# A change to a kernel

A Trainium2 kernel in Tile for eight cores. Each change is traced through the code before it is run; then its result is given, and at the end why.

## The inputs

From the reference program:

~~~python
D_MODEL = 1024
BATCH = 1
SEQ = 512
DEPTH = 1
HEAD_DIM = 64
BRANCH_WIDTH = D_MODEL // 2
N_BRANCHES = 4
Q_BLOCK = 128
FOX_HEADS = BRANCH_WIDTH // HEAD_DIM
LRU_BLOCKS = 8
LRU_BLOCK_DIM = BRANCH_WIDTH // LRU_BLOCKS
CONV_WIDTH = 4
LRU_C = 8.0
NSA_HEADS = BRANCH_WIDTH // HEAD_DIM
NSA_KV_HEADS = 2
NSA_GROUP = NSA_HEADS // NSA_KV_HEADS
NSA_KV_WIDTH = NSA_KV_HEADS * HEAD_DIM
CMP_BLOCK = 32
CMP_STRIDE = 16
CMP_HIDDEN = 2 * HEAD_DIM
SLC_BLOCK = 64
SLC_TOPK = 16
SLC_LOCAL = 2
SLC_FORCE_SCORE = 1e6
WINDOW = 512
SG_CHUNK = 128
SG_GROUPS = 8
SG_GROUP_DIM = BRANCH_WIDTH // SG_GROUPS
NORM_EPS = 1e-6
NEG_INF = -1e30
kernel_name = "hybrid_fox_rglru_nsa_sgmlp_block"
~~~

The reference program's inputs, by name, type and shape, before any split over the cores:

~~~text
x: bfloat16 [1, 512, 1024]
norm_g: bfloat16 [1, 1024]
w_in: bfloat16 [1, 1024, 10528]
b_forget: bfloat16 [1, 8]
qn_a: bfloat16 [1, 64]
kn_a: bfloat16 [1, 64]
conv_w: bfloat16 [1, 4, 512]
conv_b: bfloat16 [1, 512]
w_rg_a: bfloat16 [1, 8, 64, 64]
b_rg_a: bfloat16 [1, 512]
w_rg_x: bfloat16 [1, 8, 64, 64]
b_rg_x: bfloat16 [1, 512]
lru_lambda: bfloat16 [1, 512]
qn_c: bfloat16 [1, 64]
kn_c: bfloat16 [1, 64]
cmp_pos: bfloat16 [1, 32, 64]
cmp_k_w1: bfloat16 [1, 2048, 128]
cmp_k_w2: bfloat16 [1, 128, 64]
cmp_v_w1: bfloat16 [1, 2048, 128]
cmp_v_w2: bfloat16 [1, 128, 64]
ln_v_g: bfloat16 [1, 512]
w_spatial: bfloat16 [1, 8, 128, 128]
b_spatial: bfloat16 [1, 8, 128]
w_branch: bfloat16 [1, 4, 512, 1024]
w_out: bfloat16 [1, 1024, 1024]
~~~

## The kernel

This version passes the check below.

~~~python
from concourse import mybir, bass
G = [list(range(8))]
ALL = ("core_a", "core_b", "hbm")
BF = mybir.dt.bfloat16
F32 = mybir.dt.float32
ACT = mybir.ActivationFunctionType
OP = mybir.AluOpType
AX = mybir.AxisListType
EPS = 1e-6
NEG = -1e30
C = dict(qa=0, ka=512, va=1024, fa=1536, ga=1544, xb=2056, gb=2568, qc=3080, kcc=3592, vcc=3720,
         ksc=3848, vsc=3976, kwc=4104, vwc=4232, gate=4360, gc=4384, ud=4896, vd=5408, gd=5920, mg=6432)
def input_shard_spec():
    return {
        "b_forget": (None, ALL),
        "conv_w": (None, None, ALL),
        "conv_b": (None, ALL),
        "w_rg_a": (None, ALL, None, None),
        "b_rg_a": (None, ALL),
        "w_rg_x": (None, ALL, None, None),
        "b_rg_x": (None, ALL),
        "lru_lambda": (None, ALL),
        "ln_v_g": (None, ALL),
        "w_spatial": (None, ALL, None, None),
        "b_spatial": (None, ALL, None),
        "w_branch": (None, None, None, ALL),
    }
def kernel(tc, ins, outs):
    nc = tc.nc
    out = outs[0]
    act = nc.scalar.activation
    V, P, PE = nc.vector, nc.gpsimd, nc.tensor
    LNEXP, EXPTANH, GELU = "natural_log_exp_and_others", "exp_and_others", "gelu_and_others"
    from contextlib import ExitStack
    with ExitStack() as es:
        ET = mybir.EngineType
        first = tc.manual_schedule(engines={ET.Activation, ET.DVE, ET.Pool, ET.PE})
        first.__enter__()
        pool = es.enter_context(tc.sbuf_pool(name="sb", bufs=1))
        rot = es.enter_context(tc.sbuf_pool(name="rot", bufs=2))
        zp = es.enter_context(tc.psum_pool(name="zp", bufs=3))
        sp = es.enter_context(tc.psum_pool(name="sp", bufs=2))
        tp = es.enter_context(tc.psum_pool(name="tp", bufs=2))
        yp = es.enter_context(tc.psum_pool(name="yp", bufs=1))
        def T(shape, dt, name):
            return pool.tile(shape, dt, name=name)
        def Z(name="z"):
            return zp.tile([128, 512], F32, name="z")
        aset = nc.scalar.preload_act_table_set
        xs = T([128, 4, 1024], BF, "xs")
        xv = ins["x"][0].rearrange("(t p) d -> p t d", p=128)
        aset(LNEXP)
        gR = T([8, 128], BF, "gR")
        nc.sync.dma_start(out=gR[:], in_=ins["norm_g"][0].rearrange("(k d) -> k d", d=128))
        for t in range(4):
            nc.sync.dma_start(out=xs[:, t, :], in_=xv[:, t, :])
        pid = nc.sync.partition_id()
        grp = pid // 4
        wv = ins["w_in"][0].rearrange("(k p) c -> p k c", p=128)
        def seg(tile, off, name, idx=None):
            base = C[name]
            src = wv[:, :, base:base + 512] if idx is None else wv[:, :, base:base + 128]
            i = pid if idx is None else idx
            nc.sync.dma_start(out=tile[:, :, off:off + 64], in_=src[:, :, bass.ds(i * 64, 64)])
        wA = T([128, 8, 128], BF, "wA"); seg(wA, 0, "qa"); seg(wA, 64, "qc")
        wB = T([128, 8, 128], BF, "wB"); seg(wB, 0, "ka"); seg(wB, 64, "ud")
        wS = T([128, 8, 384], BF, "wS")
        for o, nm in enumerate(("ksc", "kwc", "kcc", "vcc", "vsc", "vwc")):
            seg(wS, 64 * o, nm, idx=grp)
        wE = T([128, 8, 64], BF, "wE"); seg(wE, 0, "xb")
        wK = T([128, 8, 132], BF, "wK"); seg(wK, 0, "va"); seg(wK, 64, "vd")
        wg32 = T([128, 8, 32], BF, "wg32")
        nc.sync.dma_start(out=wg32[:, :, 0:8], in_=wv[:, :, C["fa"]:C["fa"] + 8])
        nc.sync.dma_start(out=wg32[:, :, 8:32], in_=wv[:, :, C["gate"]:C["gate"] + 24])
        q4 = pid % 4
        wD = T([128, 8, 128], BF, "wD"); seg(wD, 0, "gb"); seg(wD, 64, "gd")
        w1 = T([128, 8, 128], BF, "w1")
        for h, w in enumerate(("cmp_k_w1", "cmp_v_w1")):
            nc.sync.dma_start(out=w1[64 * h:64 * h + 64], in_=ins[w][0].rearrange("(s d) h -> d s h", d=64)[:, bass.ds(q4 * 8, 8), :])
        posT = T([128, 8], BF, "posT")
        for h in range(2):
            nc.sync.dma_start(out=posT[64 * h:64 * h + 64, :], in_=ins["cmp_pos"][0].rearrange("s d -> d s")[:, bass.ds(q4 * 8, 8)])
        wC = T([128, 8, 128], BF, "wC"); seg(wC, 0, "ga"); seg(wC, 64, "gc")
        wM = []
        for n in range(4):
            t = T([128, 8, 128], BF, f"wM{n}")
            b = C["mg"] + n * 1024
            nc.sync.dma_start(out=t[:], in_=wv[:, :, b:b + 1024][:, :, bass.ds(pid * 128, 128)])
            wM.append(t)
        wb = T([128, 4, 4, 128], BF, "wb")
        nc.sync.dma_start(out=wb[:].rearrange("p n j c -> p n (j c)"),
                          in_=ins["w_branch"][0].rearrange("n (p j) c -> p n (j c)", j=4))
        half = pid % 2
        wo = T([128, 8, 512], BF, "wo")
        wov = ins["w_out"][0].rearrange("(k p) c -> p k c", p=128)
        nc.sync.dma_start(out=wo[:], in_=wov[:, :, bass.ds(half * 512, 512)])
        xsl = T([128, 512], BF, "xsl")
        nc.sync.dma_start(out=xsl[:], in_=ins["x"][0][bass.ds((pid // 2) * 128, 128), bass.ds(half * 512, 512)])
        ones1 = T([1, 128], BF, "ones1")
        V.memset(ones1[:], 1.0)
        zer = T([128, 512], BF, "zer")
        V.memset(zer[:], 0.0)
        ident = T([128, 128], BF, "ident")
        P.memset(ident[:], 1.0)
        P.affine_select(out=ident[:], in_=ident[:], pattern=[[-1, 128]], compare_op=OP.is_equal, fill=0.0,
                        base=0, channel_multiplier=1)
        c_eps = T([128, 1], F32, "c_eps")
        V.memset(c_eps[:], EPS)
        c_one = T([128, 1], F32, "c_one")
        V.memset(c_one[:], 1.0)
        c_tiny = T([128, 1], F32, "c_tiny")
        V.memset(c_tiny[:], 1e-35)
        ones3 = T([3, 128], BF, "ones3")
        V.memset(ones3[:], 1.0)
        bones = T([128, 128], BF, "bones")
        P.memset(bones[:], 0.0)
        P.memset(bones[0:64, 0:64], 1.0 / 64)
        P.memset(bones[64:128, 64:128], 1.0 / 64)
        col = lambda ap: ap.rearrange("(p o) -> p o", o=1)
        ld = P.dma_start
        g4 = T([128, 3], BF, "g4")
        ld(out=g4[0:64, 1:2], in_=col(ins["kn_a"][0]))
        ld(out=g4[64:128, 1:2], in_=col(ins["kn_c"][0]))
        ld(out=g4[0:64, 2:3], in_=col(ins["kn_c"][0]))
        ld(out=g4[64:128, 2:3], in_=col(ins["kn_c"][0]))
        ld(out=g4[0:64, 0:1], in_=col(ins["qn_a"][0]))
        ld(out=g4[64:128, 0:1], in_=col(ins["qn_c"][0]))
        gain = T([128, 3], F32, "gain")
        warm = zp.tile([128, 512], F32, name="z")
        for i in range(4):
            PE.matmul(warm[:], lhsT=zer[:, 0:128], rhs=zer[:], start=True, stop=True)
        for i in range(3):
            PE.matmul(warm[:], lhsT=zer[:, 0:128], rhs=zer[:], start=True, stop=True)
        gp = sp.tile([128, 8], BF, name="s")
        PE.transpose(gp[:], gR[:], ident[0:8, 0:8])
        gT = T([128, 8], BF, "gT")
        V.tensor_copy(gT[:], gp[:])
        gTf = T([128, 8], F32, "gTf")
        V.tensor_copy(gTf[:], gp[:])
        xnT = T([128, 8, 512], BF, "xnT")
        ss = T([128, 4], F32, "ss")
        rs = T([128, 4], F32, "rs")
        xn = T([128, 4, 1024], BF, "xn")
        sq = T([128, 4, 1024], BF, "sq")
        zB, zA = warm, Z()
        def ss_act(t):
            act(sq[:, t, :], xs[:, t, :], ACT.Square, accum_out=ss[:, t:t + 1])
        def ss_dve(t):
            V.scalar_tensor_tensor(out=sq[:, t, :], in0=xs[:, t, :], scalar=1.0, in1=xs[:, t, :], op0=OP.mult, op1=OP.mult,
                                   accum_out=ss[:, t:t + 1])
        def rstd(a, b):
            act(rs[:, a:b], ss[:, a:b], ACT.Ln, scale=1.0 / 1024, bias=c_eps[:])
            act(rs[:, a:b], rs[:, a:b], ACT.Exp, scale=-0.5)
        def scale(t):
            V.tensor_scalar_mul(xn[:, t, :], xs[:, t, :], rs[:, t:t + 1])
        def warmup(n, m=128):
            for _ in range(n):
                PE.matmul(dummy[:, 0:m], lhsT=zer[:, 0:128], rhs=zer[:, 0:m], start=True, stop=True)
        xps = {}
        def trans(t):
            xp = tp.tile([128, 8, 128], BF, name="pT")
            for k in range(8):
                PE.transpose(xp[:, k, :], xn[:, t, k * 128:(k + 1) * 128], ident[:])
            xps[t] = xp
        def xcopy(t):
            V.tensor_tensor(out=xnT[:, :, t * 128:(t + 1) * 128], in0=xps[t][:], in1=gT[:].unsqueeze(2).to_broadcast([128, 8, 128]),
                            op=OP.mult)
        def baf(t):
            for ps, w, lo in ((zA, wA, 0), (zB, wB, 0)):
                for k in range(8):
                    PE.matmul(ps[lo:, 128 * t:128 * t + 128], lhsT=w[:, k, :], rhs=xnT[:, k, 128 * t:128 * t + 128],
                              start=(k == 0), stop=(k == 7), skip_group_check=True)
        dummy = sp.tile([128, 512], F32, name="s")
        def xcopy_act(t, ks):
            for k in ks:
                act(xnT[:, k, t * 128:(t + 1) * 128], xps[t][:, k, :], ACT.Copy, scale=gTf[:, k:k + 1])
        ss_act(0)
        rstd(0, 1)
        scale(0)
        ss_dve(2)
        ss_act(1)
        rstd(1, 2)
        warmup(8)
        trans(0)
        scale(1)
        xcopy(0)
        warmup(8)
        trans(1)
        baf(0)
        ss_act(3)
        rstd(2, 4)
        xcopy_act(1, range(8))
        scale(2)
        trans(2)
        scale(3)
        xcopy(2)
        baf(1)
        trans(3)
        baf(2)
        xcopy(3)
        baf(3)
        V.tensor_scalar_mul(gain[:, 0:1], g4[:, 0:1], 0.125)
        V.tensor_copy(gain[:, 1:3], g4[:, 1:3])
        first.__exit__(None, None, None)
        es.enter_context(tc.manual_schedule(engines={ET.Activation, ET.PE, ET.DVE, ET.Pool}))
        maskn = T([128, 128], BF, "maskn")
        P.memset(maskn[:], 0.0)
        P.affine_select(out=maskn[:], in_=maskn[:], pattern=[[-1, 128]], compare_op=OP.is_ge, fill=NEG,
                        base=0, channel_multiplier=1)
        tri = T([128, 512], BF, "tri")
        P.memset(tri[:], 1.0)
        P.affine_select(out=tri[:], in_=tri[:], pattern=[[1, 512]], compare_op=OP.is_ge, fill=0.0,
                        base=0, channel_multiplier=-1)
        bfg = T([128, 1], BF, "bfg")
        ld(out=bfg[:], in_=ins["b_forget"][0:1, 0:1].broadcast_to([128, 1]))
        lam = T([64, 1], BF, "lam")
        ld(out=lam[:], in_=col(ins["lru_lambda"][0]))
        cw = T([64, 5], BF, "cw")
        ld(out=cw[:, 0:4], in_=ins["conv_w"][0].rearrange("j c -> c j"))
        ld(out=cw[:, 4:5], in_=col(ins["conv_b"][0]))
        brg = T([128, 1], BF, "brg")
        ld(out=brg[0:64, :], in_=col(ins["b_rg_a"][0]))
        ld(out=brg[64:128, :], in_=col(ins["b_rg_x"][0]))
        wrg = T([64, 128], BF, "wrg")
        ld(out=wrg[:, 0:64], in_=ins["w_rg_a"][0, 0])
        ld(out=wrg[:, 64:128], in_=ins["w_rg_x"][0, 0])
        w2 = T([128, 128], BF, "w2")
        ld(out=w2[:, 0:64], in_=ins["cmp_k_w2"][0])
        ld(out=w2[:, 64:128], in_=ins["cmp_v_w2"][0])
        wsp = T([128, 128], BF, "wsp")
        ld(out=wsp[:], in_=ins["w_spatial"][0, 0])
        bsp = T([1, 128], BF, "bsp")
        ld(out=bsp[:], in_=ins["b_spatial"][0, 0:1, :])
        lng = T([128, 64], BF, "lng")
        ld(out=lng[:], in_=ins["ln_v_g"][0:1, :].broadcast_to([128, 64]))
        onesr = T([1, 64], BF, "onesr")
        V.memset(onesr[:], 1.0)
        rowm = T([3, 1], F32, "rowm")
        P.memset(rowm[:], 0.0)
        P.affine_select(out=rowm[:], in_=rowm[:], pattern=[[0, 1]], compare_op=OP.not_equal, fill=-1.0,
                        base=-1, channel_multiplier=1)
        cm01 = T([128, 4, 32], F32, "cm01")
        P.memset(cm01[:], 1.0)
        P.affine_select(out=cm01[:], in_=cm01[:], pattern=[[128, 4], [-16, 32]], compare_op=OP.is_ge, fill=0.0,
                        base=-31, channel_multiplier=1)
        cmneg = T([128, 4, 32], F32, "cmneg")
        P.memset(cmneg[:], 0.0)
        P.affine_select(out=cmneg[:], in_=cmneg[:], pattern=[[128, 4], [-16, 32]], compare_op=OP.is_ge, fill=NEG,
                        base=-31, channel_multiplier=1)
        def ztile(w, ps=None):
            ps = Z() if ps is None else ps
            for k in range(8):
                PE.matmul(ps[:], lhsT=w[:, k, :], rhs=xnT[:, k, :], start=(k == 0), stop=(k == 7))
            return ps
        def qk0(ps, lo):
            s2 = rot.tile([128, 512], BF, name="s2", bufs=3)
            act(s2[lo:], ps[lo:], ACT.Square)
            return s2
        def qk1(ps, lo, s2):
            pm = tp.tile([128, 512], F32, name="pT")
            PE.matmul(pm[lo:], lhsT=bones[lo:, lo:], rhs=s2[lo:], start=True, stop=True)
            return ps, pm
        def qk2(z, gi, lo, dst):
            ps, pm = z
            rr = rot.tile([128, 512], F32, name="rr")
            act(rr[lo:], pm[lo:], ACT.Ln, bias=c_eps[lo:])
            act(rr[lo:], rr[lo:], ACT.Exp, scale=-0.5)
            V.scalar_tensor_tensor(out=dst[lo:, :], in0=ps[lo:, :], scalar=gain[lo:, gi:gi + 1], in1=rr[lo:, :],
                                   op0=OP.mult, op1=OP.mult)
        kT = T([128, 512], BF, "kT")
        qT = T([128, 512], BF, "qT")
        pidv = nc.vector.partition_id()
        q4v = pidv % 4
        pidp = nc.gpsimd.partition_id()
        vdz = T([128, 4, 64], F32, "vdz")
        fg = T([128, 4, 4], F32, "fg")
        V.tensor_copy(wK[:, :, 128:132],
                      wg32[:].rearrange("p k (s h) -> p k s h", h=8)[:, :, :, bass.ds(pidv, 1)].rearrange("p k s o -> p k (s o)"))
        xbp = T([64, 515], BF, "xbp")
        V.memset(xbp[:, 0:3], 0.0)
        zgs = T([128, 33 * 16], BF, "zgs")
        V.memset(zgs[:, 512:528], 0.0)
        kcT = T([128, 32], BF, "kcT")
        V.memset(kcT[:], 0.0)
        lk = T([64, 4], F32, "lk")
        cwf = T([64, 5], F32, "cwf")
        bh = T([128, 1], F32, "bh")
        cd = T([64, 4, 64], BF, "cd")
        own = T([128, 8, 128], BF, "own")
        P.tensor_copy(own[:], xnT[:, :, bass.ds(pidp % 4 * 128, 128)])
        zS = sp.tile([128, 512], F32, name="s")
        s1 = qk0(zA, 0)
        for c in range(2):
            for k in range(8):
                PE.matmul(zS[:, 128 * c:128 * c + 128], lhsT=wS[:, k, 128 * c:128 * c + 128], rhs=own[:, k, :],
                          start=(k == 0), stop=(k == 7), skip_group_check=True)
        for k in range(8):
            PE.matmul(zS[:, 256:384], lhsT=own[:, k, :], rhs=wS[:, k, 256:384], start=(k == 0), stop=(k == 7), skip_group_check=True)
        sS = T([128, 128], BF, "sS")
        act(sS[:], zS[:, 0:128], ACT.Square)
        s2b = rot.tile([128, 512], BF, name="s2", bufs=3)
        act(s2b[0:64], zB[0:64], ACT.Square)
        kvm = T([128, 384], BF, "kvm")
        V.tensor_copy(kvm[:, 128:384], zS[:, 128:384])
        pmS = sp.tile([128, 512], F32, name="s")
        PE.matmul(pmS[:, 0:128], lhsT=bones[:], rhs=sS[:], start=True, stop=True)
        z1 = qk1(zA, 0, s1)
        pmB = tp.tile([128, 512], F32, name="pT")
        PE.matmul(pmB[0:64], lhsT=bones[0:64, 0:64], rhs=s2b[0:64], start=True, stop=True)
        rS = T([128, 128], F32, "rS")
        act(rS[:], pmS[:, 0:128], ACT.Ln, bias=c_eps[:])
        act(rS[:], rS[:], ACT.Exp, scale=-0.5)
        V.scalar_tensor_tensor(out=kvm[:, 0:128], in0=zS[:, 0:128], scalar=gain[:, 2:3], in1=rS[:], op0=OP.mult, op1=OP.mult)
        kvall = T([128, 8, 384], BF, "kvall")
        with tc.collective(replica_groups=G, shared_outs=[kvall[:]], sems=1) as cc:
            cc.remote_dma_broadcast_einops(kvall[:], kvm[:], remote_sem=cc.sems[0], repeat="R p f -> S p R f")
            cc.wait_inc(cc.sems[0], 16, acquire=[kvall[:]])
        zE = Z()
        for k in range(8):
            PE.matmul(zE[0:64, :], lhsT=wE[:, k, :], rhs=xnT[:, k, :], start=(k == 0), stop=(k == 7))
        qk2(z1, 0, 0, qT)
        q2T = T([64, 512], BF, "q2T")
        P.tensor_copy(q2T[:], qT[64:128, :])
        rB = rot.tile([128, 512], F32, name="rr")
        act(rB[0:64], pmB[0:64], ACT.Ln, bias=c_eps[0:64])
        act(rB[0:64], rB[0:64], ACT.Exp, scale=-0.5)
        V.tensor_copy(xbp[:, 3:515], zE[0:64, :])
        V.scalar_tensor_tensor(out=kT[0:64, :], in0=zB[0:64, :], scalar=gain[0:64, 1:2], in1=rB[0:64, :], op0=OP.mult, op1=OP.mult)
        V.tensor_scalar_mul(lk[:, 0:1], lam[:], -1.0)
        V.tensor_tensor(out=lk[:, 1:2], in0=lk[:, 0:1], in1=lam[:], op=OP.min)
        V.tensor_copy(cwf[:], cw[:])
        V.tensor_scalar_mul(bh[:], brg[:], 0.5)
        for j in range(4):
            P.tensor_scalar_mul(cd[:, j, :], ident[0:64, 0:64], cwf[:, j:j + 1])
        act(lk[:, 1:2], lk[:, 1:2], ACT.Exp)
        act(lk[:, 1:2], lk[:, 1:2], ACT.Ln, bias=c_one[0:64, :])
        V.scalar_tensor_tensor(out=lk[:, 2:3], in0=lk[:, 0:1], scalar=0.0, in1=lk[:, 1:2], op0=OP.max, op1=OP.add)
        V.tensor_scalar_mul(lk[:, 3:4], lk[:, 2:3], -4.0)
        aset(GELU)
        gu = T([128, 512], BF, "gu")
        act(gu[64:128, :], zB[64:128, :], ACT.Gelu)
        vat = T([128, 4, 64], BF, "vat")
        kb = []
        for h in range(2):
            ps = sp.tile([128, 512], F32, name="s")
            kb.append(ps)
            for t in (2 * h, 2 * h + 1):
                for k in range(8):
                    PE.matmul(ps[:, 132 * (t % 2):132 * (t % 2) + 132], lhsT=xnT[:, k, t * 128:(t + 1) * 128], rhs=wK[:, k, :],
                              start=(k == 0), stop=(k == 7), skip_group_check=True)
            if h == 0:
                cvp = tp.tile([128, 512], F32, name="pT")
                for j in range(4):
                    PE.matmul(cvp[0:64, :], lhsT=cd[:, j, :], rhs=xbp[:, j:j + 512], start=(j == 0), stop=(j == 3))
                xc = T([64, 512], BF, "xc")
                V.tensor_scalar_add(xc[:], cvp[0:64, :], cwf[:, 4:5])
            pv_ = ps[:, 0:264].rearrange("p (t c) -> p t c", t=2)
            V.tensor_copy(vat[:, 2 * h:2 * h + 2, :], pv_[:, :, 0:64])
            V.tensor_copy(vdz[:, 2 * h:2 * h + 2, :], pv_[:, :, 64:128])
            V.tensor_copy(fg[:, 2 * h:2 * h + 2, :], pv_[:, :, 128:132])
        pr = tp.tile([128, 512], F32, name="pT")
        PE.matmul(pr[:], lhsT=wrg[:], rhs=xc[:], start=True, stop=True)
        thr = T([64, 512], F32, "thr")
        thi = T([64, 512], BF, "thi")
        act(thr[:], pr[0:64, :], ACT.Tanh, scale=0.5, bias=bh[0:64, :])
        gv = T([128, 4, 64], F32, "gv")
        act(gv[:], vdz[:], ACT.Gelu)
        gt = T([128, 4, 3], F32, "gt")
        act(gt[:], fg[:, :, 1:4], ACT.Tanh, scale=0.5)
        act(thi[:], pr[64:128, :], ACT.Tanh, scale=0.5, bias=bh[64:128, :])
        tl = T([64, 512], F32, "tl")
        act(tl[:], thr[:], ACT.Tanh, scale=lk[:, 3:4], bias=lk[:, 3:4])
        bst = T([128, 4, 6], F32, "bst")
        for t in range(4):
            V.bn_stats(out=bst[:, t, :], in_=gv[:, t, :])
        bsta = T([128, 8, 24], F32, "bsta")
        with tc.collective(replica_groups=G, shared_outs=[bsta[:]], sems=1) as cc:
            cc.remote_dma_broadcast_einops(bsta[:], bst[:].rearrange("p t s -> p (t s)"), remote_sem=cc.sems[0], repeat="R p f -> S p R f")
            cc.wait_inc(cc.sems[0], 16, acquire=[bsta[:]])
        xf = T([128, 4], F32, "xf")
        V.tensor_scalar_add(xf[:], fg[:, :, 0], bfg[:])
        nx = T([128, 4], F32, "nx")
        V.scalar_tensor_tensor(out=nx[:], in0=xf[:], scalar=-1.0, in1=xf[:], op0=OP.mult, op1=OP.min)
        V.tensor_scalar(gt[:], gt[:], 1.0, 0.5, OP.add, OP.mult)
        def silu_a(w):
            ps = ztile(w)
            th = rot.tile([128, 512], F32, name="th")
            act(th[:], ps[:], ACT.Tanh, scale=0.5)
            return ps, th
        def silu_b(z, name):
            o = T([128, 512], BF, name)
            V.scalar_tensor_tensor(out=o[:], in0=z[1][:], scalar=1.0, in1=z[0][:], op0=OP.add, op1=OP.mult)
            return o
        zD = silu_a(wD)
        ksw = T([128, 4, 128], BF, "ksw")
        vsw = T([128, 4, 128], BF, "vsw")
        mine = kvall[:, bass.ds((pidv // 4) * 4, 4), :]
        V.tensor_copy(zgs[:, 0:512].rearrange("p (r f) -> p r f", r=4), mine[:, :, 128:256])
        tb = T([128, 8, 31], BF, "tb")
        V.tensor_tensor(out=tb[:], in0=zgs[:, bass.ds(q4v * 8, 496)].rearrange("p (j s) -> p s j", s=16)[:, 0:8, :],
                        in1=posT[:].unsqueeze(2).to_broadcast([128, 8, 31]), op=OP.add)
        V.tensor_copy(ksw[:], mine[:, :, 0:128])
        V.scalar_tensor_tensor(out=thi[:], in0=thi[:], scalar=1.0, in1=xc[:], op0=OP.add, op1=OP.mult)
        hk, hv = sp.tile([128, 512], F32, name="s"), sp.tile([128, 512], F32, name="s")
        for s in range(8):
            for (h, a) in ((hk, 0), (hv, 64)):
                PE.matmul(h[:, 0:31], lhsT=w1[a:a + 64, s, :], rhs=tb[a:a + 64, s, :], start=(s == 0), stop=(s == 7))
        hpart = T([128, 2, 31], F32, "hpart")
        V.tensor_copy(hpart[:, 0, :], hk[:, 0:31])
        V.tensor_copy(hpart[:, 1, :], hv[:, 0:31])
        hall = T([128, 8, 62], F32, "hall")
        with tc.collective(replica_groups=G, shared_outs=[hall[:]], sems=1) as cc:
            cc.remote_dma_broadcast_einops(hall[:], hpart[:].rearrange("p a j -> p (a j)"), remote_sem=cc.sems[0], repeat="R p f -> S p R f")
            cc.wait_inc(cc.sems[0], 16, acquire=[hall[:]])
        V.tensor_copy(vsw[:], mine[:, :, 256:384])
        sD = silu_b(zD, "sD")
        gd2 = T([128, 512], BF, "gd2")
        P.tensor_mul(gd2[64:128, :], gu[64:128, :], sD[64:128, :])
        yac_ = yp.tile([128, 512], F32, name="yac_")
        for h in range(2):
            PE.matmul(yac_[64 * h:64 * h + 64, :], lhsT=zer[0:1, 0:64], rhs=zer[0:1, :], start=True, stop=True, skip_group_check=True)
        zC = silu_a(wC)
        steps = [("s", 3), ("w", 3), ("s", 2), ("w", 2), ("s", 1), ("w", 1), ("s", 0), ("w", 0), ("a", 3), ("a", 2), ("a", 1), ("a", 0)]
        kswf = ksw[:].rearrange("p r f -> p (r f)")
        sk = dict(a=(kT[:], qT, 0, vat, 0, None), s=(kswf, q2T, 0, vsw, 0, 1), w=(kswf, qT, 64, vsw, 64, 2))
        S, ST, PB, PT = {}, {}, {}, {}
        def qk(x):
            if x >= 12:
                return
            kind, i = steps[x]
            kt, qt, r0, _, _, g = sk[kind]
            n = 128 * (i + 1)
            s = sp.tile([128, 512], F32, name="s")
            PE.matmul(s[:, n - 128:n], lhsT=ident[:], rhs=maskn[:], start=True, stop=False, skip_group_check=True)
            PE.matmul(s[:, 0:n], lhsT=qt[r0:r0 + 64, 128 * i:n], rhs=kt[r0:r0 + 64, 0:n], start=False, stop=True, skip_group_check=True)
            if g is None:
                PE.matmul(s[:, 0:n], lhsT=ones3[:], rhs=caug[:, 0:n], start=False, stop=True, skip_group_check=True)
            st = rot.tile([128, 4], F32, name="st", bufs=4)
            V.tensor_reduce(out=st[:, 0:1], in_=s[:, 0:n], axis=AX.X, op=OP.max, negate=True)
            S[x], ST[x] = s, st
        def ex(x):
            if x >= 12:
                return
            kind, i = steps[x]
            g = sk[kind][5]
            n = 128 * (i + 1)
            s, st = S[x], ST[x]
            p = rot.tile([128, 512], BF, name="p", bufs=3)
            act(p[:, 0:n], s[:, 0:n], ACT.Exp, bias=st[:, 0:1], accum_out=st[:, 1:2])
            V.reciprocal(st[:, 2:3], st[:, 1:2])
            if g is not None:
                V.tensor_scalar(p[:, 0:n], p[:, 0:n], st[:, 2:3], gt[:, i, g:g + 1], OP.mult, OP.mult)
            else:
                V.tensor_scalar_mul(p[:, 0:n], p[:, 0:n], st[:, 2:3])
            PB[x] = p
        def tr(x):
            i = steps[x][1]
            pp = tp.tile([128, 4, 128], BF, name="pT")
            for j in range(i + 1):
                PE.transpose(pp[:, j, :], PB[x][:, 128 * j:128 * j + 128], ident[:])
            pt = rot.tile([128, 4, 128], BF, name="pt", bufs=3)
            nc.scalar.copy(pt[:, 0:i + 1, :], pp[:, 0:i + 1, :])
            PT[x] = pt
        def pv(x):
            if x < 0:
                return
            kind, i = steps[x]
            _, _, _, vt, v0, _ = sk[kind]
            ro = 0 if kind == "a" else 64
            for j in range(i + 1):
                PE.matmul(yac_[ro:ro + 64, 128 * i:128 * i + 128], lhsT=vt[:, j, v0:v0 + 64], rhs=PT[x][:, j, :],
                          start=False, stop=True, skip_group_check=True)
        def it(x):
            qk(x + 2)
            ex(x + 1)
            tr(x)
            pv(x - 1)
        thm, zm, mm = {}, {}, {}
        def mhalf(n, h):
            if h == 0:
                zm[n] = Z()
            for k in range(4 * h, 4 * h + 4):
                PE.matmul(zm[n][:], lhsT=wM[n][:, k, :], rhs=xnT[:, k, :], start=(k == 0), stop=(k == 7))
        def mtanh(n):
            t = T([128, 512], BF, f"thm{n}")
            act(t[:], zm[n][:], ACT.Tanh, scale=0.5)
            thm[n] = t
        def proj(n):
            ps = Z()
            for j in range(4):
                PE.matmul(ps[:], lhsT=wb[:, n, j, :], rhs=yall[n][:, j, :], start=(j == 0), stop=(j == 3))
            return ps
        def pmul(n, ps):
            m = rot.tile([128, 512], BF, name="m", bufs=4)
            V.scalar_tensor_tensor(out=m[:], in0=thm[n][:], scalar=1.0, in1=ps[:], op0=OP.add, op1=OP.mult)
            mm[n] = m
        yac = T([128, 512], BF, "yac")
        ybd = T([128, 512], BF, "ybd")
        yall = [T([128, 4, 512], BF, f"yall{n}") for n in range(4)]
        def gather(n, src):
            with tc.collective(replica_groups=G, shared_outs=[yall[n][:]], sems=1) as cc:
                cc.remote_dma_broadcast_einops(yall[n][:], src, remote_sem=cc.sems[0], repeat="R (a j) f -> S (R a) j f", sizes={"j": 4})
                cc.wait_inc(cc.sems[0], 16, acquire=[yall[n][:]])
        qk(0)
        qk(1)
        aset(LNEXP)
        act(nx[:], nx[:], ACT.Exp)
        act(nx[:], nx[:], ACT.Ln, bias=c_one[:])
        la = T([64, 512], F32, "la")
        act(la[:], thr[:], ACT.Exp, scale=lk[:, 3:4], bias=lk[:, 3:4])
        a2 = T([64, 512], F32, "a2")
        sC = silu_b(zC, "sC")
        V.scalar_tensor_tensor(out=a2[:], in0=la[:], scalar=-1.0, in1=la[:], op0=OP.mult, op1=OP.mult)
        V.scalar_tensor_tensor(out=a2[:], in0=a2[:], scalar=-1.0, in1=tl[:], op0=OP.add, op1=OP.mult)
        nls = T([128, 4], F32, "nls")
        V.scalar_tensor_tensor(out=nls[:], in0=xf[:], scalar=0.0, in1=nx[:], op0=OP.min, op1=OP.subtract)
        V.tensor_scalar_mul(nls[:], nls[:], -1.0)
        lsw = T([128, 4, 3], BF, "lsw")
        hi = T([128, 4], BF, "hi")
        V.tensor_copy(hi[:], nls[:])
        V.tensor_copy(lsw[:, :, 0:2], hi[:].unsqueeze(2).to_broadcast([128, 4, 2]))
        V.tensor_tensor(out=lsw[:, :, 2], in0=nls[:], in1=hi[:], op=OP.subtract)
        mv = T([128, 4, 2], F32, "mv")
        bst2 = T([128, 4, 48], F32, "bst2")
        V.tensor_copy(bst2[:].rearrange("p t (r s) -> p t r s", s=6), bsta[:].rearrange("p r (t s) -> p t r s", s=6))
        for t in range(4):
            V.bn_aggr(out=mv[:, t, :], in_=bst2[:, t, :])
        ri = T([128, 4], F32, "ri")
        act(ri[:], mv[:, :, 1], ACT.Ln, bias=c_eps[:])
        act(ri[:], ri[:], ACT.Exp, scale=-0.5)
        ex(0)
        mhalf(1, 0)
        hx = T([128, 62], F32, "hx")
        he = T([128, 62], F32, "he")
        V.tensor_reduce(out=hx[:], in_=hall[:, bass.ds((pidv // 4) * 4, 4), :].rearrange("p r f -> p f r"), axis=AX.X, op=OP.add)
        act(he[:], hx[:], ACT.Exp, scale=-1.0)
        V.tensor_scalar_add(he[:], he[:], 1.0)
        V.reciprocal(he[:], he[:])
        hs = T([128, 62], BF, "hs")
        V.tensor_mul(hs[:], hx[:], he[:])
        act(a2[:], a2[:], ACT.Ln, bias=c_tiny[0:64, :])
        act(a2[:], a2[:], ACT.Exp, scale=0.5)
        mhalf(1, 1)
        kc = Z()
        PE.matmul(kc[64:128, 0:31], lhsT=w2[:, 0:64], rhs=hs[:, 0:31], start=True, stop=True, skip_group_check=True)
        vc = Z()
        PE.matmul(vc[0:31, 0:64], lhsT=hs[:, 31:62], rhs=w2[:, 64:128], start=True, stop=True)
        kcz = T([128, 32], F32, "kcz")
        V.tensor_copy(kcz[64:128, 0:31], kc[64:128, 0:31])
        kc2 = T([128, 32], BF, "kc2")
        V.tensor_mul(kc2[64:128, 0:31], kcz[64:128, 0:31], kcz[64:128, 0:31])
        vcs = T([32, 64], BF, "vcs")
        V.tensor_copy(vcs[0:31, :], vc[0:31, 0:64])
        it(0)
        vn = T([128, 4, 64], BF, "vn")
        for t in range(4):
            V.tensor_scalar(gv[:, t, :], gv[:, t, :], mv[:, t, 0:1], ri[:, t:t + 1], OP.subtract, OP.mult)
        V.tensor_tensor(out=vn[:], in0=gv[:], in1=lng[:].unsqueeze(1).to_broadcast([128, 4, 64]), op=OP.mult)
        km = Z()
        PE.matmul(km[64:128, 0:31], lhsT=bones[64:128, 64:128], rhs=kc2[64:128, 0:31], start=True, stop=True)
        mhalf(3, 0)
        cps = Z()
        for j in range(4):
            PE.matmul(cps[0:3, 128 * j:512], lhsT=lsw[:, j, :], rhs=tri[:, 0:512 - 128 * j],
                      start=(j == 0), stop=True, skip_group_check=True)
        kr = T([128, 32], F32, "kr")
        act(kr[64:128, 0:31], km[64:128, 0:31], ACT.Ln, bias=c_eps[64:128])
        act(kr[64:128, 0:31], kr[64:128, 0:31], ACT.Exp, scale=-0.5)
        aset(EXPTANH)
        mtanh(1)
        it(1)
        V.scalar_tensor_tensor(out=kcT[64:128, 0:31], in0=kcz[64:128, 0:31], scalar=gain[64:128, 1:2], in1=kr[64:128, 0:31],
                               op0=OP.mult, op1=OP.mult)
        V.scalar_tensor_tensor(out=a2[:], in0=thi[:], scalar=0.5, in1=a2[:], op0=OP.mult, op1=OP.mult)
        hb = T([64, 512], F32, "hb")
        V.tensor_tensor_scan(out=hb[:], data0=la[:], data1=a2[:], initial=0.0, op0=OP.mult, op1=OP.add)
        mhalf(3, 1)
        chi = T([3, 512], BF, "chi")
        V.tensor_copy(chi[:], cps[0:3, :])
        caug = T([3, 512], BF, "caug")
        V.scalar_tensor_tensor(out=caug[:], in0=chi[:], scalar=rowm[:], in1=cps[0:3, :], op0=OP.mult, op1=OP.add)
        it(2)
        V.scalar_tensor_tensor(out=ybd[0:64, :], in0=hb[:], scalar=0.5, in1=sD[0:64, :], op0=OP.mult, op1=OP.mult)
        gather(1, ybd[0:64, :])
        wtp = tp.tile([128, 128], BF, name="pT")
        PE.transpose(wtp[:], wsp[:], ident[:])
        wT = T([128, 128], BF, "wT")
        V.tensor_tensor(out=wT[:], in0=wtp[:], in1=tri[:, 0:128], op=OP.mult)
        mtanh(3)
        sc = Z()
        for i in range(4):
            PE.matmul(sc[:, 32 * i:32 * i + 32], lhsT=qT[64:128, 128 * i:128 * i + 128], rhs=kcT[64:128, :], start=True, stop=True,
                      skip_group_check=True)
        it(3)
        scm = T([128, 4, 32], F32, "scm")
        cst = T([128, 2, 4], F32, "cst")
        V.tensor_tensor(out=scm[:], in0=sc[:, 0:128].rearrange("p (i c) -> p i c", i=4), in1=cmneg[:], op=OP.add)
        V.tensor_reduce(out=cst[:, 0, :], in_=scm[:], axis=AX.X, op=OP.max)
        V.tensor_tensor(out=scm[:], in0=scm[:], in1=cst[:, 0, :].unsqueeze(2).to_broadcast([128, 4, 32]), op=OP.subtract)
        act(scm[:], scm[:], ACT.Exp)
        mx = Z()
        PE.matmul(mx[64:128, :], lhsT=onesr[:], rhs=bsp[:].unsqueeze(1).to_broadcast([1, 4, 128]), start=True, stop=True, skip_group_check=True)
        for t in range(4):
            PE.matmul(mx[64:128, 128 * t:128 * t + 128], lhsT=vn[:, t, :], rhs=wT[:], start=False, stop=True, skip_group_check=True)
        mhalf(0, 0)
        it(4)
        V.scalar_tensor_tensor(out=ybd[64:128, :], in0=mx[64:128, :], scalar=0.5, in1=gd2[64:128, :], op0=OP.mult, op1=OP.mult)
        gather(3, ybd[64:128, :])
        V.tensor_mul(scm[:], scm[:], cm01[:])
        V.tensor_reduce(out=cst[:, 1, :], in_=scm[:], axis=AX.X, op=OP.add)
        V.tensor_scalar_max(cst[:, 1, :], cst[:, 1, :], 1e-30)
        V.reciprocal(cst[:, 1, :], cst[:, 1, :])
        V.tensor_mul(cst[:, 1, :], cst[:, 1, :], gt[:, :, 0])
        pc = T([128, 4, 32], BF, "pc")
        V.tensor_tensor(out=pc[:], in0=scm[:], in1=cst[:, 1, :].unsqueeze(2).to_broadcast([128, 4, 32]), op=OP.mult)
        mhalf(0, 1)
        it(5)
        pcp = Z()
        pcpb = pcp[:].bitcast(BF)
        for i in range(4):
            PE.transpose(pcpb[0:32, 128 * i:128 * i + 128], pc[:, i, :], ident[:])
        pcT = T([32, 512], BF, "pcT")
        V.tensor_copy(pcT[:], pcpb[0:32, 0:512])
        mtanh(0)
        it(6)
        mhalf(2, 0)
        it(7)
        PE.matmul(yac_[64:128, :], lhsT=vcs[0:31, :], rhs=pcT[0:31, :], start=False, stop=True, skip_group_check=True)
        mhalf(2, 1)
        it(8)
        V.scalar_tensor_tensor(out=yac[64:128, :], in0=yac_[64:128, :], scalar=0.5, in1=sC[64:128, :], op0=OP.mult, op1=OP.mult)
        gather(2, yac[64:128, :])
        p1 = proj(1)
        mtanh(2)
        it(9)
        pmul(1, p1)
        p3 = proj(3)
        it(10)
        pmul(3, p3)
        it(11)
        pv(11)
        V.scalar_tensor_tensor(out=yac[0:64, :], in0=yac_[0:64, :], scalar=0.5, in1=sC[0:64, :], op0=OP.mult, op1=OP.mult)
        gather(0, yac[0:64, :])
        V.tensor_add(mm[1][:], mm[1][:], mm[3][:])
        p2 = proj(2)
        pmul(2, p2)
        V.tensor_add(mm[1][:], mm[1][:], mm[2][:])
        dummy2 = sp.tile([128, 512], F32, name="s")
        def warm2(n):
            for _ in range(n):
                PE.matmul(dummy2[:], lhsT=zer[:, 0:128], rhs=zer[:], start=True, stop=True)
        warm2(4)
        p0 = proj(0)
        pmul(0, p0)
        mfin = T([128, 4, 2, 128], BF, "mfin")
        mr, ma = mm[0][:].rearrange("p (s t) -> p s t", t=128), mm[1][:].rearrange("p (s t) -> p s t", t=128)
        for h in range(2):
            V.tensor_add(mfin[:, :, h, :], ma, mr)
        warm2(12)
        mT = T([128, 8, 128], BF, "mT")
        with tc.collective(replica_groups=G, shared_outs=[mT[:]], sems=1) as cc:
            cc.remote_dma_broadcast_einops(mT[:], mfin[:].rearrange("p s h t -> p (s h) t"), remote_sem=cc.sems[0], rearrange="R p S t -> S p R t")
            cc.wait_inc(cc.sems[0], 16, acquire=[mT[:]])
        fp = Z()
        for k in range(8):
            PE.matmul(fp[:], lhsT=mT[:, k, :], rhs=wo[:, k, :], start=(k == 0), stop=(k == 7))
        fin = T([128, 512], BF, "fin")
        V.scalar_tensor_tensor(out=fin[:], in0=fp[:], scalar=0.5, in1=xsl[:], op0=OP.mult, op1=OP.add)
        fall = T([128, 8, 512], BF, "fall")
        with tc.collective(replica_groups=G, shared_outs=[fall[:]], sems=1) as cc:
            cc.remote_dma_broadcast_einops(fall[:], fin[:], remote_sem=cc.sems[0], repeat="R p f -> S p R f")
            cc.wait_inc(cc.sems[0], 16, acquire=[fall[:]])
        ov = out[0].rearrange("(t p) c -> p t c", p=128)
        fv = fall[:].rearrange("p (t h) c -> p t (h c)", h=2)
        for h in range(2):
            (nc.sync if h else nc.scalar).dma_start(out=ov[:, 2 * h:2 * h + 2, :], in_=fv[:, 2 * h:2 * h + 2, :])
~~~

## The check

Each version is built for the chip and then run in the instruction-level simulator with its race detector on. The run must end, and the outputs must be finite and agree with the reference within bounds. A version can fail by a data race, a semaphore race, a deadlock, NaN or inf, wrong values, a read of memory that it has not written, or a refusal by the build. The simulator fills memory that was never written with NaN and refuses most reads of bytes that still belong to an earlier tile. Tile gives a tile its slot at its first write; tiles of one tag take their slots in the order in which the code first writes them, while other ready work may be reordered; a deadlock over slots is found when the kernel is built. The race detector takes semaphore waits and drains, with what follows from them, as order. Queue order serves between TensorE's matmuls and transposes, except in the row-tile case below; on another engine it does not order a compute instruction's write after an earlier compute instruction's read, whatever the distance. It also counts as data races, when nothing orders them, two engines on one PSUM bank and 32-partition quadrant, reads included; two matmuls from different row tiles of one tiling mode into one bank and quadrant; and two Pool instructions in which different Q7 cores both read or both write the same 16 partitions, the cores being counted from each operand's start partition. A wait on an engine's compute instruction covers its earlier compute instructions. Most reads of SBUF or PSUM bytes last written under another tensor's name are refused, padding included.

## Change 1, to the kernel above

~~~diff
--- before.py
+++ after.py
@@ -81,23 +81,30 @@
         for h in range(2):
             nc.sync.dma_start(out=posT[64 * h:64 * h + 64, :], in_=ins["cmp_pos"][0].rearrange("s d -> d s")[:, bass.ds(q4 * 8, 8)])
         wC = T([128, 8, 128], BF, "wC"); seg(wC, 0, "ga"); seg(wC, 64, "gc")
-        wM = []
-        for n in range(4):
+        wM = {}
+        def load_m(n, gate=True):
             t = T([128, 8, 128], BF, f"wM{n}")
+            if gate:
+                V.memset(t[0:1, 0, 0:1], 0.0)
             b = C["mg"] + n * 1024
             nc.sync.dma_start(out=t[:], in_=wv[:, :, b:b + 1024][:, :, bass.ds(pid * 128, 128)])
-            wM.append(t)
+            wM[n] = t
+        load_m(1, False)
         wb = T([128, 4, 4, 128], BF, "wb")
-        nc.sync.dma_start(out=wb[:].rearrange("p n j c -> p n (j c)"),
-                          in_=ins["w_branch"][0].rearrange("n (p j) c -> p n (j c)", j=4))
+        def load_wb():
+            V.memset(wb[0:1, 0, 0, 0:1], 0.0)
+            nc.sync.dma_start(out=wb[:].rearrange("p n j c -> p n (j c)"),
+                              in_=ins["w_branch"][0].rearrange("n (p j) c -> p n (j c)", j=4))
         half = pid % 2
         wo = T([128, 8, 512], BF, "wo")
-        wov = ins["w_out"][0].rearrange("(k p) c -> p k c", p=128)
-        nc.sync.dma_start(out=wo[:], in_=wov[:, :, bass.ds(half * 512, 512)])
         xsl = T([128, 512], BF, "xsl")
-        nc.sync.dma_start(out=xsl[:], in_=ins["x"][0][bass.ds((pid // 2) * 128, 128), bass.ds(half * 512, 512)])
-        ones1 = T([1, 128], BF, "ones1")
-        V.memset(ones1[:], 1.0)
+        def load_wo():
+            V.memset(wo[0:1, 0, 0:1], 0.0)
+            wov = ins["w_out"][0].rearrange("(k p) c -> p k c", p=128)
+            nc.sync.dma_start(out=wo[:], in_=wov[:, :, bass.ds(half * 512, 512)])
+            nc.sync.dma_start(out=xsl[:], in_=ins["x"][0][bass.ds((pid // 2) * 128, 128), bass.ds(half * 512, 512)])
+        pidv = nc.vector.partition_id()
+        q4v = pidv % 4
         zer = T([128, 512], BF, "zer")
         V.memset(zer[:], 0.0)
         ident = T([128, 128], BF, "ident")
@@ -269,13 +276,8 @@
                                    op0=OP.mult, op1=OP.mult)
         kT = T([128, 512], BF, "kT")
         qT = T([128, 512], BF, "qT")
-        pidv = nc.vector.partition_id()
-        q4v = pidv % 4
-        pidp = nc.gpsimd.partition_id()
         vdz = T([128, 4, 64], F32, "vdz")
         fg = T([128, 4, 4], F32, "fg")
-        V.tensor_copy(wK[:, :, 128:132],
-                      wg32[:].rearrange("p k (s h) -> p k s h", h=8)[:, :, :, bass.ds(pidv, 1)].rearrange("p k s o -> p k (s o)"))
         xbp = T([64, 515], BF, "xbp")
         V.memset(xbp[:, 0:3], 0.0)
         zgs = T([128, 33 * 16], BF, "zgs")
@@ -287,7 +289,7 @@
         bh = T([128, 1], F32, "bh")
         cd = T([64, 4, 64], BF, "cd")
         own = T([128, 8, 128], BF, "own")
-        P.tensor_copy(own[:], xnT[:, :, bass.ds(pidp % 4 * 128, 128)])
+        V.tensor_copy(own[:], xnT[:, :, bass.ds(q4v * 128, 128)])
         zS = sp.tile([128, 512], F32, name="s")
         s1 = qk0(zA, 0)
         for c in range(2):
@@ -337,6 +339,8 @@
         V.scalar_tensor_tensor(out=lk[:, 2:3], in0=lk[:, 0:1], scalar=0.0, in1=lk[:, 1:2], op0=OP.max, op1=OP.add)
         V.tensor_scalar_mul(lk[:, 3:4], lk[:, 2:3], -4.0)
         aset(GELU)
+        V.tensor_copy(wK[:, :, 128:132],
+                      wg32[:].rearrange("p k (s h) -> p k s h", h=8)[:, :, :, bass.ds(pidv, 1)].rearrange("p k s o -> p k (s o)"))
         gu = T([128, 512], BF, "gu")
         act(gu[64:128, :], zB[64:128, :], ACT.Gelu)
         vat = T([128, 4, 64], BF, "vat")
@@ -384,7 +388,7 @@
         V.tensor_scalar(gt[:], gt[:], 1.0, 0.5, OP.add, OP.mult)
         def silu_a(w):
             ps = ztile(w)
-            th = rot.tile([128, 512], F32, name="th")
+            th = rot.tile([128, 512], BF, name="th")
             act(th[:], ps[:], ACT.Tanh, scale=0.5)
             return ps, th
         def silu_b(z, name):
@@ -392,9 +396,12 @@
             V.scalar_tensor_tensor(out=o[:], in0=z[1][:], scalar=1.0, in1=z[0][:], op0=OP.add, op1=OP.mult)
             return o
         zD = silu_a(wD)
+        zC = silu_a(wC)
         ksw = T([128, 4, 128], BF, "ksw")
         vsw = T([128, 4, 128], BF, "vsw")
         mine = kvall[:, bass.ds((pidv // 4) * 4, 4), :]
+        load_m(3)
+        load_m(0)
         V.tensor_copy(zgs[:, 0:512].rearrange("p (r f) -> p r f", r=4), mine[:, :, 128:256])
         tb = T([128, 8, 31], BF, "tb")
         V.tensor_tensor(out=tb[:], in0=zgs[:, bass.ds(q4v * 8, 496)].rearrange("p (j s) -> p s j", s=16)[:, 0:8, :],
@@ -414,12 +421,12 @@
             cc.wait_inc(cc.sems[0], 16, acquire=[hall[:]])
         V.tensor_copy(vsw[:], mine[:, :, 256:384])
         sD = silu_b(zD, "sD")
+        sC = silu_b(zC, "sC")
         gd2 = T([128, 512], BF, "gd2")
         P.tensor_mul(gd2[64:128, :], gu[64:128, :], sD[64:128, :])
         yac_ = yp.tile([128, 512], F32, name="yac_")
         for h in range(2):
             PE.matmul(yac_[64 * h:64 * h + 64, :], lhsT=zer[0:1, 0:64], rhs=zer[0:1, :], start=True, stop=True, skip_group_check=True)
-        zC = silu_a(wC)
         steps = [("s", 3), ("w", 3), ("s", 2), ("w", 2), ("s", 1), ("w", 1), ("s", 0), ("w", 0), ("a", 3), ("a", 2), ("a", 1), ("a", 0)]
         kswf = ksw[:].rearrange("p r f -> p (r f)")
         sk = dict(a=(kT[:], qT, 0, vat, 0, None), s=(kswf, q2T, 0, vsw, 0, 1), w=(kswf, qT, 64, vsw, 64, 2))
@@ -508,10 +515,7 @@
         act(nx[:], nx[:], ACT.Ln, bias=c_one[:])
         la = T([64, 512], F32, "la")
         act(la[:], thr[:], ACT.Exp, scale=lk[:, 3:4], bias=lk[:, 3:4])
-        a2 = T([64, 512], F32, "a2")
-        sC = silu_b(zC, "sC")
-        V.scalar_tensor_tensor(out=a2[:], in0=la[:], scalar=-1.0, in1=la[:], op0=OP.mult, op1=OP.mult)
-        V.scalar_tensor_tensor(out=a2[:], in0=a2[:], scalar=-1.0, in1=tl[:], op0=OP.add, op1=OP.mult)
+        ex(0)
         nls = T([128, 4], F32, "nls")
         V.scalar_tensor_tensor(out=nls[:], in0=xf[:], scalar=0.0, in1=nx[:], op0=OP.min, op1=OP.subtract)
         V.tensor_scalar_mul(nls[:], nls[:], -1.0)
@@ -520,6 +524,8 @@
         V.tensor_copy(hi[:], nls[:])
         V.tensor_copy(lsw[:, :, 0:2], hi[:].unsqueeze(2).to_broadcast([128, 4, 2]))
         V.tensor_tensor(out=lsw[:, :, 2], in0=nls[:], in1=hi[:], op=OP.subtract)
+        mhalf(1, 0)
+        a2 = T([64, 512], F32, "a2")
         mv = T([128, 4, 2], F32, "mv")
         bst2 = T([128, 4, 48], F32, "bst2")
         V.tensor_copy(bst2[:].rearrange("p t (r s) -> p t r s", s=6), bsta[:].rearrange("p r (t s) -> p t r s", s=6))
@@ -528,60 +534,62 @@
         ri = T([128, 4], F32, "ri")
         act(ri[:], mv[:, :, 1], ACT.Ln, bias=c_eps[:])
         act(ri[:], ri[:], ACT.Exp, scale=-0.5)
-        ex(0)
-        mhalf(1, 0)
+        it(0)
         hx = T([128, 62], F32, "hx")
         he = T([128, 62], F32, "he")
         V.tensor_reduce(out=hx[:], in_=hall[:, bass.ds((pidv // 4) * 4, 4), :].rearrange("p r f -> p f r"), axis=AX.X, op=OP.add)
         act(he[:], hx[:], ACT.Exp, scale=-1.0)
+        V.scalar_tensor_tensor(out=a2[:], in0=la[:], scalar=-1.0, in1=la[:], op0=OP.mult, op1=OP.mult)
+        V.scalar_tensor_tensor(out=a2[:], in0=a2[:], scalar=-1.0, in1=tl[:], op0=OP.add, op1=OP.mult)
         V.tensor_scalar_add(he[:], he[:], 1.0)
         V.reciprocal(he[:], he[:])
         hs = T([128, 62], BF, "hs")
         V.tensor_mul(hs[:], hx[:], he[:])
-        act(a2[:], a2[:], ACT.Ln, bias=c_tiny[0:64, :])
-        act(a2[:], a2[:], ACT.Exp, scale=0.5)
         mhalf(1, 1)
-        kc = Z()
-        PE.matmul(kc[64:128, 0:31], lhsT=w2[:, 0:64], rhs=hs[:, 0:31], start=True, stop=True, skip_group_check=True)
-        vc = Z()
-        PE.matmul(vc[0:31, 0:64], lhsT=hs[:, 31:62], rhs=w2[:, 64:128], start=True, stop=True)
-        kcz = T([128, 32], F32, "kcz")
-        V.tensor_copy(kcz[64:128, 0:31], kc[64:128, 0:31])
-        kc2 = T([128, 32], BF, "kc2")
-        V.tensor_mul(kc2[64:128, 0:31], kcz[64:128, 0:31], kcz[64:128, 0:31])
-        vcs = T([32, 64], BF, "vcs")
-        V.tensor_copy(vcs[0:31, :], vc[0:31, 0:64])
-        it(0)
-        vn = T([128, 4, 64], BF, "vn")
-        for t in range(4):
-            V.tensor_scalar(gv[:, t, :], gv[:, t, :], mv[:, t, 0:1], ri[:, t:t + 1], OP.subtract, OP.mult)
-        V.tensor_tensor(out=vn[:], in0=gv[:], in1=lng[:].unsqueeze(1).to_broadcast([128, 4, 64]), op=OP.mult)
-        km = Z()
-        PE.matmul(km[64:128, 0:31], lhsT=bones[64:128, 64:128], rhs=kc2[64:128, 0:31], start=True, stop=True)
-        mhalf(3, 0)
         cps = Z()
         for j in range(4):
             PE.matmul(cps[0:3, 128 * j:512], lhsT=lsw[:, j, :], rhs=tri[:, 0:512 - 128 * j],
                       start=(j == 0), stop=True, skip_group_check=True)
+        it(1)
+        chi = T([3, 512], BF, "chi")
+        V.tensor_copy(chi[:], cps[0:3, :])
+        caug = T([3, 512], BF, "caug")
+        V.scalar_tensor_tensor(out=caug[:], in0=chi[:], scalar=rowm[:], in1=cps[0:3, :], op0=OP.mult, op1=OP.add)
+        kcv = Z()
+        PE.matmul(kcv[64:128, 0:31], lhsT=w2[:, 0:64], rhs=hs[:, 0:31], start=True, stop=True, skip_group_check=True)
+        PE.matmul(kcv[0:31, 64:128], lhsT=hs[:, 31:62], rhs=w2[:, 64:128], start=True, stop=True, skip_group_check=True)
+        kcz = T([128, 32], F32, "kcz")
+        V.tensor_copy(kcz[64:128, 0:31], kcv[64:128, 0:31])
+        kc2 = T([128, 32], BF, "kc2")
+        V.tensor_mul(kc2[64:128, 0:31], kcz[64:128, 0:31], kcz[64:128, 0:31])
+        vcs = T([32, 64], BF, "vcs")
+        V.tensor_copy(vcs[0:31, :], kcv[0:31, 64:128])
+        act(a2[:], a2[:], ACT.Ln, bias=c_tiny[0:64, :])
+        act(a2[:], a2[:], ACT.Exp, scale=0.5)
+        mhalf(3, 0)
+        km = kcv[:, 256:288]
+        PE.matmul(km[64:128, 0:31], lhsT=bones[64:128, 64:128], rhs=kc2[64:128, 0:31], start=True, stop=True)
         kr = T([128, 32], F32, "kr")
         act(kr[64:128, 0:31], km[64:128, 0:31], ACT.Ln, bias=c_eps[64:128])
         act(kr[64:128, 0:31], kr[64:128, 0:31], ACT.Exp, scale=-0.5)
         aset(EXPTANH)
         mtanh(1)
-        it(1)
+        load_m(2)
+        load_wb()
         V.scalar_tensor_tensor(out=kcT[64:128, 0:31], in0=kcz[64:128, 0:31], scalar=gain[64:128, 1:2], in1=kr[64:128, 0:31],
                                op0=OP.mult, op1=OP.mult)
         V.scalar_tensor_tensor(out=a2[:], in0=thi[:], scalar=0.5, in1=a2[:], op0=OP.mult, op1=OP.mult)
         hb = T([64, 512], F32, "hb")
         V.tensor_tensor_scan(out=hb[:], data0=la[:], data1=a2[:], initial=0.0, op0=OP.mult, op1=OP.add)
+        vn = T([128, 4, 64], BF, "vn")
+        for t in range(4):
+            V.tensor_scalar(gv[:, t, :], gv[:, t, :], mv[:, t, 0:1], ri[:, t:t + 1], OP.subtract, OP.mult)
+        V.tensor_tensor(out=vn[:], in0=gv[:], in1=lng[:].unsqueeze(1).to_broadcast([128, 4, 64]), op=OP.mult)
         mhalf(3, 1)
-        chi = T([3, 512], BF, "chi")
-        V.tensor_copy(chi[:], cps[0:3, :])
-        caug = T([3, 512], BF, "caug")
-        V.scalar_tensor_tensor(out=caug[:], in0=chi[:], scalar=rowm[:], in1=cps[0:3, :], op0=OP.mult, op1=OP.add)
         it(2)
         V.scalar_tensor_tensor(out=ybd[0:64, :], in0=hb[:], scalar=0.5, in1=sD[0:64, :], op0=OP.mult, op1=OP.mult)
         gather(1, ybd[0:64, :])
+        load_wo()
         wtp = tp.tile([128, 128], BF, name="pT")
         PE.transpose(wtp[:], wsp[:], ident[:])
         wT = T([128, 128], BF, "wT")
~~~

### Trace

1. The hunks in order.
 - `wM` becomes a dict. `load_m(n, gate)` writes one bf16 element by DVE, then loads the tile by sync DMA. `wb`, `wo` and `xsl` get deferred loaders. `ones1` goes. `pidv`, `q4v` move up.
 - `pidp` goes; the `wK[:, :, 128:132]` copy leaves its place.
 - `own` is copied by DVE at `q4v * 128`, formerly by Pool.
 - The `wK` copy reappears after `aset(GELU)`.
 - `th` in `rot` becomes bf16.
 - `silu_a(wC)` moves directly after `silu_a(wD)` (tags `z`, `th`); `load_m(3)` and `load_m(0)` are placed before the `zgs` copy.
 - `sC` moves beside `sD`.
 - `ex(0)`, `mhalf(1, 0)`, `it(0)`, `it(1)`, the `a2` ops, `cps`, `caug` and `vn` change place. `kc` and `vc` merge into one bank `kcv`, and `km` becomes its columns 256:288. `load_m(2)`, `load_wb()` and `load_wo()` are added.

2. Removed names. `ones1` has no remaining reader; the later users are `onesr`, `ones3` and `bones`. `pidp` was read only by the old `own` copy. `wM[n]` in `mhalf` works with integer dict keys 0..3. Closed.

3. Gated loads. `V.memset(t[0:1, 0, 0:1], 0.0)` writes 2 bytes on partition 0, and the DMA then overwrites them. Is the pair of writes ordered? Both name the same tile, so Tile records a write-after-write dependency and makes the DMA wait for DVE. The readers come later in code:
 - `mhalf(3, 0)` follows `load_m(3)`.
 - `mhalf(0, 0)` follows `load_m(0)`, which is placed before the `zgs` copy.
 - `mhalf(2, 0)` after `it(6)` follows `load_m(2)`.
 - `proj(1)` follows `load_wb()`.
 - The final `fp` matmul reads `wo`, and `fin` reads `xsl`; both follow `load_wo()`.
 `load_m(1, False)` loads at once. Every byte is written before its first read, because the DMA covers the whole tile.

4. Can a waiting sync DMA close a cycle? The memsets wait for no DMA of their own tile, and nothing earlier on DVE needs tiles 3, 0, 2, `wb` or `wo`. The sync queue order 3, 0, 2, `wb`, `wo` follows the DVE order of the gates. The output DMA comes last and depends on everything. No cycle.

5. Index values. `pid` belongs to sync and is used later on sync; `pidv` belongs to DVE and is used only on DVE. `bass.ds(q4v * 128, 128)` runs from 0 to 384+128 = 512, the width of `xnT`. Source and destination are SBUF bf16 `[128, 8, 128]`, legal for DVE. `own` depends on every `xcopy` and on the ACT copy of block 1 through `xnT`; Tile tracks that. The `zS` matmuls read `own` after it. Closed.

6. The moved `wK` copy. Is `wK` read before columns 128:132 are written? The only reader is the `kb` loop, `rhs=wK[:, k, :]`, which stands after the new copy. Its inputs are `wg32`, filled by two DMAs over all 32 columns. Closed.

7. Slots of tag `z`, three banks. First writes up to `zm[2]`: `warm`/`zB`, `zA`, `zE`, `zD`, `zC`, `zm[1]`, `cps`, `kcv`, `zm[3]`, `sc`, `mx`, `zm[0]`, `pcp`, `zm[2]`.
 - At `zC` the earlier tenants are done: `zA` by `qk2`, `zE` by the `xbp` copy, `zB` by `gu` and the `kT` op; all precede on their queues.
 - `zD`, `zC`, `zm[1]` fill three banks. `sD` and `sC` free two, and they stand on DVE before any op that needs `cps` or `kcv`.
 - `cps` and `kcv` take those. `zm[3]` at `mhalf(3, 0)` then needs `cps` (freed by `caug`) while `zm[1]` waits for `mtanh(1)`. `caug` is on DVE before the `kcv` copies and needs only the `cps` matmuls, which precede on TensorE. So `zm[3]` gets its bank.
 - `km` follows `mhalf(3, 0)` on TensorE and needs `kc2`, which needs only earlier matmuls. `kr` follows on ACT, then `mtanh(1)`. `sc` and `mx` take the banks of `zm[1]` and `kcv`; `mtanh(3)` frees one for `zm[0]`.
 - From there the order is the old one: `scm` frees `sc`, `ybd[64:128]` frees `mx`.
 No deadlock over slots.

8. Tags `s`, `pT`, `th`, `p`. `qk(0)` and `qk(1)` hold both `s` banks; `ex(0)` releases the first before `it(0)` calls `qk(2)`. `hk`, `hv` were freed by `hpart`. `it(1)` calls `qk(3)`, after `ex(1)` of `it(0)`. `th` has two buffers for two tiles. `tr` has `pT` with two slots, each freed by `nc.scalar.copy`. Closed.

9. The shared bank `kcv`. The first matmul writes partitions 64..127, columns 0..30; the second writes partitions 0..30, columns 64..127. Does the second `start=True` damage the first? The Trainium skill says, on the PSUM page, that it clears bits, not data, over the bank in the quadrants written: quadrant 0 only. The first sits in quadrants 2 and 3. Both contract over 128 partitions, so no two row tiles meet.

10. `km` clears bits of quadrants 2 and 3 and writes columns 256..286. The `kc` data in columns 0..30 was already copied to `kcz`, on which `kc2` and thus `km` depends. No accumulation follows, so cleared bits do no harm. `km` is a 64-row matmul at row 64, ordered after `kcz` by a semaphore. `vcs` reads quadrant 0 while `km` writes quadrants 2 and 3; different quadrants do not collide, and Tile also orders accesses to one bank of one tensor. `kr` on ACT reads `km` behind the matmul. Is `km` without `skip_group_check` a problem? Every earlier group in the bank has `stop=True`, so none is open; the printed lines do not show the check itself, which leaves a small doubt.

11. Shapes in the merge: `lhsT=hs[:, 31:62]` gives 31 rows, `rhs` 64 columns, output `kcv[0:31, 64:128]`. `vcs[0:31]` copies exactly these, and `pcT[0:31]` matches them later. Correct.

12. Activation sets. `zC`'s Tanh now runs under the GELU set, where it ran before too, ahead of `aset(LNEXP)`. `ex(0)`, `it(0)`, `it(1)`, `he`, the `a2` Ln and Exp and `kr` all precede `aset(EXPTANH)`, and use Exp, Ln or Copy. Closed.

13. Data order of `a2`: -la², then (a2-1)·tl, then Ln, Exp, then `thi` times 0.5, then the scan. The sequence is preserved, with `la` from ACT earlier. `caug` is assigned before `it(6)` first calls `qk(8)`, the first "a" step. `vn` is ready before `mx`; `ri` and `mv` precede it. `gt` is finished before `ex(0)`. Closed.

14. Values. `th` in bf16 adds an error near 2^-9 to 1+tanh, like the existing bf16 `thm`; the product is rounded to bf16 anyway. The bounds are not printed, but this is on the scale of the other roundings.

15. Space falls: `th` loses 2 KiB and `ones1` goes. `kcv` needs one bank where two served.

16. No fault survives. The riskiest new access is `km` in the bank of `kcv`; the dependence through `V.tensor_mul(kc2[64:128, 0:31], ...)` closes it, with the separate quadrant of `vcs`. The remaining doubts are the group check and the bf16 `th`. The forecast is a pass.

Verdict before the run: it passes the check (chance of passing: 82 in 100).

### Result

The version passed the check.

## Why change 1 passed

A near version deadlocked:

~~~text
concourse.bass_interp.DeadlockException: Deadlock detected!
Tile z_750 (needed by I-751, InstMatmult from kernel.py::554) is waiting for a slot of tag 'z' (without tag= or offset=, a tile's tag is its name) of pool 'zp' (bufs=3); all of that tag's slots are held by z_588, z_679, z_725.
If the tiles on a line above must be live at the same time, raise bufs= for their tag or give some of them another tag.
Core 0, ins I-752, InstMatmult from kernel.py::555 deadlocked waiting for instruction I-751, InstMatmult from kernel.py::554 to start in instruction I-752
[cut]
~~~

From that version to this one:

~~~diff
--- before.py
+++ after.py
@@ -422,4 +422,5 @@
         V.tensor_copy(vsw[:], mine[:, :, 256:384])
         sD = silu_b(zD, "sD")
+        sC = silu_b(zC, "sC")
         gd2 = T([128, 512], BF, "gd2")
         P.tensor_mul(gd2[64:128, :], gu[64:128, :], sD[64:128, :])
@@ -551,4 +552,8 @@
                       start=(j == 0), stop=True, skip_group_check=True)
         it(1)
+        chi = T([3, 512], BF, "chi")
+        V.tensor_copy(chi[:], cps[0:3, :])
+        caug = T([3, 512], BF, "caug")
+        V.scalar_tensor_tensor(out=caug[:], in0=chi[:], scalar=rowm[:], in1=cps[0:3, :], op0=OP.mult, op1=OP.add)
         kcv = Z()
         PE.matmul(kcv[64:128, 0:31], lhsT=w2[:, 0:64], rhs=hs[:, 0:31], start=True, stop=True, skip_group_check=True)
@@ -563,5 +568,5 @@
         act(a2[:], a2[:], ACT.Exp, scale=0.5)
         mhalf(3, 0)
-        km = Z()
+        km = kcv[:, 256:288]
         PE.matmul(km[64:128, 0:31], lhsT=bones[64:128, 64:128], rhs=kc2[64:128, 0:31], start=True, stop=True)
         kr = T([128, 32], F32, "kr")
@@ -570,5 +575,4 @@
         aset(EXPTANH)
         mtanh(1)
-        sC = silu_b(zC, "sC")
         load_m(2)
         load_wb()
@@ -583,8 +587,4 @@
         V.tensor_tensor(out=vn[:], in0=gv[:], in1=lng[:].unsqueeze(1).to_broadcast([128, 4, 64]), op=OP.mult)
         mhalf(3, 1)
-        chi = T([3, 512], BF, "chi")
-        V.tensor_copy(chi[:], cps[0:3, :])
-        caug = T([3, 512], BF, "caug")
-        V.scalar_tensor_tensor(out=caug[:], in0=chi[:], scalar=rowm[:], in1=cps[0:3, :], op0=OP.mult, op1=OP.add)
         it(2)
         V.scalar_tensor_tensor(out=ybd[0:64, :], in0=hb[:], scalar=0.5, in1=sD[0:64, :], op0=OP.mult, op1=OP.mult)
~~~

The weakest place is tag `z`, three banks, between `silu_a(wC)` and `mtanh(1)`. With `cps` now first written ahead of `kcv`, the tiles `zC`, `zm[1]` and `cps` would fill all three at `kcv` unless one is released first. `mtanh(1)`, which frees `zm[1]`, stands on ACT after `kr`; `kr` needs `km`, and `km` needs `kc2`, computed from `kcz`, the copy of `kcv`. So one of `zC` and `cps` must be freed ahead of `kcv` and the other ahead of `zm[3]`, neither of them behind `mtanh(1)` or `kr`. Here `sC = silu_b(zC, "sC")` beside `sD` frees `zC`, and `caug`, right after `it(1)`, frees `cps`. `kcv` and `zm[3]` then find banks.

The near version had `sC` after `mtanh(1)` and `chi`/`caug` after `mhalf(3, 1)`. Its message shows `z_750` waiting, with `z_588`, `z_679` and `z_725` holding the slots. Line 554 is the first `kcv` matmul, two lines below `it(1)` at 552 in the diff; so the holders are `zC`, `zm[1]` and `cps`. None could be released before `kcv` ran.

By the code, the `sC` move alone would stall again at `zm[3]` or `km` (not run). With both moves, a separate `km = Z()` would also find the bank `kcv` leaves (not run).

The deciding rule, from the message and the check's text, is that a tile's first write waits until one of its tag's slots is free. The code fixes the order on these engines with `tc.manual_schedule`.

On a chip. No chip run of this version is shown, and a pass in the simulator leaves that open.

The trace in hindsight. Step 7 decided the case: it lists the tenants of tag `z` in order, names `sD` and `sC` as freeing two banks before `cps` and `kcv`, and has `caug` free `cps` for `zm[3]` before `km`, `kr` and `mtanh(1)`. That is the cycle the near version ran into. Step 16 names `km` inside the bank of `kcv` as the riskiest access, whereas the near run shows the slots of `z` to be the closer risk.

The pass settles the doubts left open in steps 10 and 14 for the check: the group check on `km`, whose code is not printed, and the bf16 `th` against bounds that are not printed. Step 4's sync-queue order was partly assumed, since sync is not among the manually scheduled engines. Step 15 counts only `kc` and `vc`: `km` also had a tile of its own before, so `kcv` stands for three tiles of tag `z`.

To carry over. When a PSUM tile's first write is moved earlier under a fixed engine order, list the live tiles of its tag at each later first write, and, where they hold every slot, check that the release of at least one stands ahead of the chain that needs the next slot.
